# A change to a kernel

A Trainium2 kernel in Tile. Each change is traced through the code before it is run; then its result is given, and at the end why.

## The reference

~~~python
import math
import jax, jax.numpy as jnp
from jax import lax
import numpy as np
D_MODEL = 1024
BATCH = 1
SEQ = 1024
DEPTH = 1
PLE_DIM = 256
NORM_EPS = 1e-6
S5_WIDTH = 512
S5_GROUP = 16
S5_GROUPS = S5_WIDTH // S5_GROUP
S5_STATE = 64
S5_DT_MIN = 1e-3
S5_DT_MAX = 1e-1
LRU_WIDTH = 1280
LRU_HEADS = 10
LRU_HEAD_DIM = LRU_WIDTH // LRU_HEADS
LRU_C = 8.0
CONV_WIDTH = 4
IN_SPLITS = (
    S5_WIDTH,
    2 * S5_WIDTH,
    2 * S5_WIDTH + LRU_WIDTH,
    2 * S5_WIDTH + 2 * LRU_WIDTH,
    2 * S5_WIDTH + 2 * LRU_WIDTH + D_MODEL,
)
IN_COLS = 2 * S5_WIDTH + 2 * LRU_WIDTH + 2 * D_MODEL
kernel_name = 'hybrid_s5_rglru_gated_parallel'
def rms_norm(x, g):
    xf = x.astype(jnp.float32)
    y = xf * lax.rsqrt(jnp.mean(xf * xf, axis=-1, keepdims=True) + NORM_EPS)
    return (y * g.astype(jnp.float32)).astype(x.dtype)
def _linear_combine(e1, e2):
    a1, b1 = e1
    a2, b2 = e2
    return (a1 * a2, a2 * b1 + b2)
def s5_ssm(u, a_re, a_im, log_dt, b_re, b_im, c_re, c_im, d_skip):
    f32 = jnp.float32
    bsz, seqlen, _ = u.shape
    uf = u.astype(f32)
    ug = uf.reshape(bsz, seqlen, S5_GROUPS, S5_GROUP)
    lam = lax.complex(a_re.astype(f32), a_im.astype(f32))
    dt = jnp.exp(log_dt.astype(f32))[:, None]
    a_bar = jnp.exp(lam * dt)
    zoh = (a_bar - 1.0) / lam
    b = lax.complex(b_re.astype(f32), b_im.astype(f32))
    b_bar = zoh[..., None] * b
    bu = lax.complex(jnp.einsum('blgc,gnc->lbgn', ug, jnp.real(b_bar)),
                     jnp.einsum('blgc,gnc->lbgn', ug, jnp.imag(b_bar)))
    a_seq = jnp.broadcast_to(a_bar[None, None], (seqlen, 1, S5_GROUPS, S5_STATE))
    _, states = lax.associative_scan(_linear_combine, (a_seq, bu), axis=0)
    y = (jnp.einsum('lbgn,gcn->blgc', jnp.real(states), c_re.astype(f32))
         - jnp.einsum('lbgn,gcn->blgc', jnp.imag(states), c_im.astype(f32)))
    y = y.reshape(bsz, seqlen, S5_WIDTH) + d_skip.astype(f32) * uf
    return y.astype(u.dtype)
def causal_depthwise_conv(x, w, b):
    y = lax.conv_general_dilated(
        x, w[:, None, :].astype(x.dtype), window_strides=(1,),
        padding=[(CONV_WIDTH - 1, 0)],
        dimension_numbers=('NWC', 'WIO', 'NWC'),
        feature_group_count=x.shape[-1])
    return y + b
def rg_lru(x, w_a, b_a, w_x, b_x, lam):
    f32 = jnp.float32
    bsz, seqlen, _ = x.shape
    xf = x.astype(f32)
    xh = xf.reshape(bsz, seqlen, LRU_HEADS, LRU_HEAD_DIM)
    r = jax.nn.sigmoid(jnp.einsum('blhi,hij->blhj', xh, w_a.astype(f32)).reshape(bsz, seqlen, LRU_WIDTH)
                       + b_a.astype(f32))
    i = jax.nn.sigmoid(jnp.einsum('blhi,hij->blhj', xh, w_x.astype(f32)).reshape(bsz, seqlen, LRU_WIDTH)
                       + b_x.astype(f32))
    log_a = -LRU_C * r * jax.nn.softplus(-lam.astype(f32))
    a = jnp.exp(log_a)
    mult = jnp.sqrt(-jnp.expm1(2.0 * log_a))
    _, h = lax.associative_scan(_linear_combine, (a, mult * (i * xf)), axis=1)
    return h.astype(x.dtype)
def setup_inputs(seed: int = 0) -> dict:
    key = jax.random.key(seed)
    ks = jax.random.split(key, 32)
    f32 = jnp.float32
    def nrm(k, shape, scale):
        return jax.random.normal(k, shape, f32) * scale
    L, D, G, N, C, HD = DEPTH, D_MODEL, S5_GROUPS, S5_STATE, S5_GROUP, LRU_HEAD_DIM
    x = nrm(ks[0], (BATCH, SEQ, D), 1.0)
    p = nrm(ks[1], (DEPTH, BATCH, SEQ, PLE_DIM), 1.0)
    g_pre = 1.0 + nrm(ks[2], (L, D), 0.05)
    w_in = nrm(ks[3], (L, D, IN_COLS), D ** -0.5)
    s5_a_re = -0.5 + nrm(ks[4], (L, G, N), 0.01)
    s5_a_im = math.pi * jnp.arange(N, dtype=f32)[None, None, :] + nrm(ks[5], (L, G, N), 0.01)
    s5_log_dt = jax.random.uniform(ks[6], (L, G), f32, math.log(S5_DT_MIN), math.log(S5_DT_MAX))
    s5_b_re = nrm(ks[7], (L, G, N, C), C ** -0.5)
    s5_b_im = nrm(ks[8], (L, G, N, C), C ** -0.5)
    s5_c_re = nrm(ks[9], (L, G, C, N), N ** -0.5)
    s5_c_im = nrm(ks[10], (L, G, C, N), N ** -0.5)
    s5_d = nrm(ks[11], (L, S5_WIDTH), 1.0)
    w_glu = nrm(ks[12], (L, S5_WIDTH, 2 * S5_WIDTH), S5_WIDTH ** -0.5)
    w_bs = nrm(ks[13], (L, S5_WIDTH, D), S5_WIDTH ** -0.5)
    conv_w = nrm(ks[14], (L, CONV_WIDTH, LRU_WIDTH), CONV_WIDTH ** -0.5)
    conv_b = nrm(ks[15], (L, LRU_WIDTH), 0.01)
    lru_w_a = nrm(ks[16], (L, LRU_HEADS, HD, HD), HD ** -0.5)
    lru_b_a = nrm(ks[17], (L, LRU_WIDTH), 0.01)
    lru_w_x = nrm(ks[18], (L, LRU_HEADS, HD, HD), HD ** -0.5)
    lru_b_x = nrm(ks[19], (L, LRU_WIDTH), 0.01)
    a_c = jax.random.uniform(ks[20], (L, LRU_WIDTH), f32, 0.9, 0.999)
    sig = a_c ** (1.0 / LRU_C)
    lru_lambda = jnp.log(sig) - jnp.log1p(-sig)
    w_bl = nrm(ks[21], (L, LRU_WIDTH, D), LRU_WIDTH ** -0.5)
    w_out = nrm(ks[22], (L, D, D), D ** -0.5)
    g_post = 1.0 + nrm(ks[23], (L, D), 0.05)
    w_ple = nrm(ks[24], (L, PLE_DIM, D), PLE_DIM ** -0.5)
    w_ple_gate = nrm(ks[25], (L, D, D), D ** -0.5)
    return {
        'x': x, 'p': p, 'g_pre': g_pre, 'w_in': w_in,
        's5_a_re': s5_a_re, 's5_a_im': s5_a_im, 's5_log_dt': s5_log_dt,
        's5_b_re': s5_b_re, 's5_b_im': s5_b_im, 's5_c_re': s5_c_re, 's5_c_im': s5_c_im,
        's5_d': s5_d, 'w_glu': w_glu, 'w_bs': w_bs,
        'conv_w': conv_w, 'conv_b': conv_b,
        'lru_w_a': lru_w_a, 'lru_b_a': lru_b_a, 'lru_w_x': lru_w_x, 'lru_b_x': lru_b_x,
        'lru_lambda': lru_lambda, 'w_bl': w_bl, 'w_out': w_out, 'g_post': g_post,
        'w_ple': w_ple, 'w_ple_gate': w_ple_gate,
    }
def reference(x, p, g_pre, w_in, s5_a_re, s5_a_im, s5_log_dt, s5_b_re, s5_b_im,
              s5_c_re, s5_c_im, s5_d, w_glu, w_bs, conv_w, conv_b,
              lru_w_a, lru_b_a, lru_w_x, lru_b_x, lru_lambda, w_bl, w_out, g_post,
              w_ple, w_ple_gate):
    for i in range(DEPTH):
        h = rms_norm(x, g_pre[i])
        proj = h @ w_in[i]
        s5_x, s5_g, lru_x, lru_g, gate_s, gate_l = jnp.split(proj, IN_SPLITS, axis=-1)
        y_s = s5_ssm(s5_x, s5_a_re[i], s5_a_im[i], s5_log_dt[i], s5_b_re[i], s5_b_im[i],
                     s5_c_re[i], s5_c_im[i], s5_d[i])
        glu_a, glu_b = jnp.split(jax.nn.gelu(y_s) @ w_glu[i], 2, axis=-1)
        y_s = glu_a * jax.nn.sigmoid(glu_b) * jax.nn.silu(s5_g)
        z_s = y_s @ w_bs[i]
        c = causal_depthwise_conv(lru_x, conv_w[i], conv_b[i])
        y_l = rg_lru(c, lru_w_a[i], lru_b_a[i], lru_w_x[i], lru_b_x[i], lru_lambda[i])
        z_l = (y_l * jax.nn.silu(lru_g)) @ w_bl[i]
        merged = jax.nn.sigmoid(gate_s) * z_s + jax.nn.sigmoid(gate_l) * z_l
        x = x + rms_norm(merged @ w_out[i], g_post[i])
        x = x + (p[i] @ w_ple[i]) * jax.nn.sigmoid(x @ w_ple_gate[i])
    return x
_drawn_inputs = setup_inputs
def setup_inputs(seed=0):
    import zlib
    import numpy as np
    out = dict(_drawn_inputs(seed))
    spreads = {}
    factors = {'s5_a_re': 200.0,
     'lru_b_a': 40.976,
     'lru_b_x': 25.912,
     's5_a_im': 29.096,
     's5_log_dt': 31.104,
     's5_b_re': 40.144,
     's5_b_im': 40.672,
     's5_c_re': 40.568,
     's5_c_im': 39.968}
    for name, (base, spread) in spreads.items():
        noise = np.random.default_rng([zlib.crc32(name.encode()), seed]).standard_normal(out[name].shape)
        drawn = base * np.exp(spread * noise) if base else spread * noise
        out[name] = __import__('jax').numpy.asarray(drawn.astype(out[name].dtype))
    for name, factor in factors.items():
        out[name] = (out[name] * factor).astype(out[name].dtype)
    return out
~~~

## The kernel

This version passes the check below. Parts that the changes do not touch are left out, as marked.

~~~python
import math
from contextlib import ExitStack
import concourse.bass as bass
import concourse.tile as tile
from concourse import mybir
from concourse._compat import with_exitstack
from concourse.masks import make_identity
F32 = mybir.dt.float32
F32R = mybir.dt.float32r
I32 = mybir.dt.int32
AF = mybir.ActivationFunctionType
ALU = mybir.AluOpType
PSUM = bass.MemoryType.PSUM
DRAM = bass.MemoryType.DRAM
P = 128
NT = 1024
HT = 512
ND = 8
NS = 4
NL = 10
EPS = 1e-6
MAGIC = 12582912.0
# ... lines 23 to 25 left out
TWO_PI = (6.28125, 0.0019340515136718750, 1.2552365660667419e-06, -4.6957524e-10)
CPAR = (("g_pre", 8), ("g_post", 8), ("lam", 10), ("b_a", 10), ("b_x", 10), ("conv_b", 10), ("conv_w", 40))
SPAR = (("a_re", 48), ("a_im", 48), ("log_dt", 48), ("d_skip", 32), ("b", 1024), ("c", 1024))
PARTS = ("A11", "S2", "A12", "S3", "S1", "A22", "S4")
PARTS_EARLY_12 = ("A11", "S2", "A12", "S1", "S3", "S4", "A22")
def weight_plan():
    blocks, quads = [], []
    def chunk(names):
        first = len(blocks)
        blocks.extend(names)
        return (first, len(names))
    def cut(c):
        for o in range(0, c[1], 4):
            quads.append(("plain", c, o, min(4, c[1] - o)))
    def col(name, m, ks):
        return [(name, k, m) for k in ks]
    def plain(names):
        for o in range(0, len(names), 8):
            cut(chunk(names[o:o + 8]))
    def pairs(name, rows, nk, gates=None, parts=PARTS):
        h = nk // 2
        lo, hi = range(h), range(h, nk)
        c0 = chunk([b for ks in (lo, hi) for r in rows for b in col(name, r[0], ks)])
        c1 = chunk([b for ks in (lo, hi) for r in rows for b in col(name, r[1], ks)])
        for n, part in enumerate(parts):
            quads.append((part, c0, c1, 4))
            if n == 0 and gates is not None:
                plain([("w_a", gates, 0), ("w_x", gates, 0)])
# ... lines 54 to 58 left out
    for m in (36, 38, 40, 42, 28, 30, 32, 34, 4):
        pairs("w_in", [(m, m + 1)], ND)
    for m in range(NL):
        pairs("w_in", [(8 + m, 18 + m)], ND, m - 1 if m else None, PARTS_EARLY_12)
    pairs("w_in", [(6, 7)], ND, NL - 1)
    for d in range(ND):
        if d == 3:
# ... lines 66 to 75 left out
    def outs(m, ks):
        cut(chunk(col("w_out", m, ks) + col("w_out", m + 2, ks)))
# ... lines 78 to 80 left out
    for m in range(0, ND, 2):
        c0, c1 = (chunk(col("w_out", m + i, range(ND))) for i in range(2))
        quads.extend((part, c0, c1, 4) for part in ("O2", "S3", "S1", "O4" if m else "S4"))
    for m, ks in ((1, hi), (5, hi), (4, hi)):
        outs(m, ks)
    cs = [chunk(col("w_ple_gate", m, range(ND))) for m in range(ND)]
    for h in range(2):
        if not h:
            for ks in (lo, hi):
                cut(chunk(col("w_ple_gate", 0, ks) + col("w_ple_gate", 1, ks)))
        for c in cs[0 if h else 2:]:
            cut(c)
    return blocks, quads
BLOCKS, QUADS = weight_plan()
FIRST = {"A11": 6, "O2": 3}
class Weights:
    RING = 6
    RAW = 4
    def __init__(self, ctx, tc, src):
        self.nc = tc.nc
        self.src = src
        self.rawp = ctx.enter_context(tc.tile_pool(name="wraw", bufs=self.RAW))
        self.tmp = ctx.enter_context(tc.tile_pool(name="wtmp", bufs=1))
        self.ring = ctx.enter_context(tc.tile_pool(name="wring", bufs=self.RING))
# ... lines 105 to 112 left out
    def load(self, c):
        if c[1] == 2:
            t = self.tmp.tile([P, 2 * P], F32, tag="rawg", name=f"wraw{self.loads}")
        else:
            t = self.rawp.tile([P, 8 * P], F32, tag="raw", name=f"wraw{self.loads}")
        self.loads += 1
        self.nc.sync.dma_start(t[:, :c[1] * P], self.src[:, c[0] * P:(c[0] + c[1]) * P])
        return t
    def fetch(self, upto):
        while self.fetched <= min(upto, len(QUADS) - 1):
            q = QUADS[self.fetched]
            need = 2 if q[0] in FIRST else 1 if q[0] == "plain" and q[2] == 0 else 0
            small = need == 1 and q[1][1] == 2
            live = self.live[small] = [i for i in self.live[small] if i >= len(self.done)]
            if need + len(live) > (1 if small else self.RAW):
                return
            if need:
                last = self.fetched + (FIRST[q[0]] if need == 2 else 1 if q[1][1] > 4 else 0)
                last += q[0] == "A11" and self.fetched + 1 < len(QUADS) and QUADS[self.fetched + 1][0] == "plain"
                live += [last] * need
# ... lines 133 to 136 left out
    def sum(self, upto):
        G = self.nc.gpsimd
        while len(self.ready) <= min(upto, len(QUADS) - 1):
# ... lines 140 to 145 left out
            def add(name, a, b, op, into=None):
                if into is None:
                    s[name] = self.tmp.tile([P, HT], F32, tag=name, name=f"w{name}_{i}")
                else:
                    s[name] = s[into]
                G.tensor_tensor(s[name], s[a], s[b], op)
# ... lines 152 to 166 left out
    def make(self, upto):
        nc = self.nc
        while len(self.done) <= min(upto, len(QUADS) - 1):
# ... lines 170 to 172 left out
            t = self.ring.tile([P, 2, 4, P], F32R, tag="q", name=f"wq{i}")
            hi = t[:, 0].rearrange("p b m -> p (b m)")[:, :n * P]
            lo = t[:, 1].rearrange("p b m -> p (b m)")[:, :n * P]
            nc.scalar.activation(hi, src, AF.Copy)
            eng = nc.vector if QUADS[i][0] == "O4" else nc.gpsimd
            eng.tensor_tensor(lo, src, hi.bitcast(F32), ALU.subtract)
            self.done.append(t)
    def next(self):
        self.make(self.pos)
        t = self.done[self.pos]
        n = QUADS[self.pos][3]
        self.pos += 1
        return [(t[:, 0, b, :], t[:, 1, b, :]) for b in range(n)]
    def ahead(self, held=1):
        n = self.pos + self.RING - 1 - held
        self.make(n)
        self.fetch(n + 8)
        self.sum(n + 2)
# ... lines 191 to 200 left out
):
    nc = tc.nc
    V, S, G, T = nc.vector, nc.scalar, nc.gpsimd, nc.tensor
    const = ctx.enter_context(tc.tile_pool(name="const", bufs=1))
    dram = ctx.enter_context(tc.tile_pool(name="dram", bufs=1, space=DRAM))
    pp = ctx.enter_context(tc.tile_pool(name="pp", bufs=6, space=PSUM))
    px = ctx.enter_context(tc.tile_pool(name="px", bufs=2, space=PSUM))
    W = Weights(ctx, tc, w)
    pages = ctx.enter_context(tc.tile_pool(name="pages", bufs=1))
    page_pool = {i: pages for i in range(14)}
    def page(i, name, dt=F32R):
        return page_pool[i].tile([P, 2 * NT], dt, tag=f"pg{i}", name=name)
    ple_d = dram.tile([ND, P, NT], F32, name="ple_d")
    sgl_d = dram.tile([ND, P, NT], F32, name="sgl_d")
    sgs_d = dram.tile([ND, P, NT], F32, name="sgs_d")
    sil_d = dram.tile([NS, P, NT], F32, name="sil_d")
    ms_d = dram.tile([ND, P, NT], F32, name="ms_d")
    yl_d = dram.tile([NL, P, NT], F32, name="yl_d")
    u_d = dram.tile([NS, 8, 16, 8, P], F32, name="u_d")
    y_d = dram.tile([NS, 8, 16, 8, P], F32, name="y_d")
    def cst(shape, name, value=None, dt=F32):
        t = const.tile(shape, dt, name=name)
        if value is not None:
            V.memset(t, value)
        return t
# ... lines 226 to 229 left out
    cp_t = cst([P, sum(n for _, n in CPAR)], "cp_t")
    sp8 = cst([P, NL], "sp8")
    nsp8 = cst([P, NL], "nsp8")
    cp = {}
    o = 0
# ... lines 235 to 239 left out
    HALF = [slice(0, HT), slice(HT, NT)]
    def split(hi, lo, src, eng=None):
        S.activation(hi, src, AF.Copy)
        (eng or V).tensor_tensor(lo, src, hi.bitcast(F32), ALU.subtract)
    def three(ps, wb, xb, start, stop, more=False):
        (wh, wl), (xh, xl) = wb, xb
        T.matmul(ps, wh, xh, start=start, stop=False, skip_group_check=more)
        T.matmul(ps, wh, xl, start=False, stop=False, skip_group_check=more)
        T.matmul(ps, wl, xh, start=False, stop=stop, skip_group_check=more)
    def bank(name):
        return pp.tile([P, HT], F32, tag="pp", name=name)
    bg = []
    def tick():
        for g in list(bg):
            if next(g, bg) is bg:
                bg.remove(g)
    def drain():
        while bg:
            tick()
# ... lines 259 to 287 left out
    def strassen(ops, kh, npr, pool, name, dest, done, early_12=False, post=lambda: None):
        rng = range(npr)
        def run(op, banks, start):
            W.ahead()
            q = W.next()
            for i in rng:
                for k in range(kh):
                    three(banks[i], q[i * kh + k], ops[op](k), start and k == 0, k == kh - 1, not start)
            tick()
        def banks(n):
            return [bank(f"{name}{n}{i}") for i in rng]
        xs = banks("X")
        run("B11", xs, True)
        u2 = pool if isinstance(pool, list) else [
            pool.tile([P, HT], F32, tag=f"u2{i}", name=f"{name}u2{i}", bufs=1) for i in rng]
# ... lines 303 to 318 left out
        for n, (op, bs, _, _) in enumerate(mid):
            run(op, bs, True)
            for i in rng:
                V.tensor_tensor(c22[i], c22[i] if n else u2[i], bs[i], ALU.add)
                if n:
                    done(i, "22", c22[i])
            post()
        for n, (_, bs, which, op) in enumerate(mid):
            run(op, bs, False)
            for i in rng:
                c = dest(i, which)
                c = u2[i] if n and c is None else c
                V.tensor_tensor(c, u2[i], bs[i], ALU.add)
                done(i, which, c)
            post()
    def build_ops(q, ops, lo_eng):
        q11, q12, q21, q22 = q
        split(*ops["B11"], q11, lo_eng())
        split(*ops["B22"], q22, lo_eng())
        yield
        V.tensor_tensor(q11, q12, q11, ALU.subtract)
        V.tensor_tensor(q12, q22, q12, ALU.subtract)
        V.tensor_tensor(q22, q22, q11, ALU.subtract)
        split(*ops["T2"], q22, lo_eng())
        yield
        split(*ops["B21"], q21, lo_eng())
        V.tensor_tensor(q21, q21, q22, ALU.subtract)
        split(*ops["T3"], q12, lo_eng())
        yield
        split(*ops["T1"], q11, lo_eng())
        split(*ops["T4"], q21, lo_eng())
        yield
    def tok_rstd(v, ssq, n, name, res, diag):
        nch = n // P
        ps = px.tile([P, HT], F32, tag="px", name=f"pst_{name}")
# ... lines 354 to 366 left out
        for h in range(n // HT):
            pb = px.tile([P, HT], F32, tag="px", name=f"psb_{name}_{h}")
# ... lines 369 to 408 left out
    def weave(*gens):
        gens = list(gens)
        while gens:
            for g in list(gens):
                if next(g, weave) is weave:
                    gens.remove(g)
            yield
    def quarter(t):
        return t.rearrange("p (k n) -> p k n", n=HT)
    tc.swap_default_side()
    u2x = ExitStack()
    u2p = u2x.enter_context(tc.tile_pool(name="u2p", bufs=1))
    s5x = ExitStack()
    sk = s5x.enter_context(tc.tile_pool(name="sk", bufs=1))
    pctx = ExitStack()
    prob = pctx.enter_context(tc.tile_pool(name="prob", bufs=1))
    pro = pctx.enter_context(tc.tile_pool(name="pro", bufs=1))
    x_half = [pool.tile([P, 4, NT], F32, name=f"xt{i}") for i, pool in enumerate((pro, prob))]
    def xt(k, s=slice(0, NT)):
        return x_half[k // 4][:, k % 4, s]
    def two_rows(i, name, dt=F32):
        return page(i, name, dt).rearrange("p (k n) -> p k n", k=2)
# ... lines 431 to 436 left out
    NPAR = sum(n for _, n in SPAR)
    NPT = NPAR - 2048
    pt = scratch[:, :NPT]
    braw = page(7, "braw", F32)
    ET = mybir.EngineType
    ctx.enter_context(tc.manual_schedule(engines={ET.PE, ET.DVE, ET.Activation, ET.Pool}))
    sgn = sk.tile([P, 1], F32, name="sgn")
    bb = sk.tile([P, 2, 512], F32, name="bb")
    d_skip = sk.tile([16, 32], F32, name="d_skip")
    r8 = sk.tile([P, 16], F32, name="r8")
    sinp = sk.tile([P, 160], F32, name="sinp")
    cosp = sk.tile([P, 160], F32, name="cosp")
    pw = sk.tile([P, 2, 9, 32], F32, name="pw")
    toep = sk.tile([P, 4, P], F32, name="toep")
    tq = sk.tile([P, 4, 32], F32, name="tq")
# ... lines 452 to 454 left out
    def load_x(ks):
        for k in ks:
            nc.sync.dma_start(xt(k), x[k * P:(k + 1) * P, :])
    W.fetch(0)
    for k in range(2):
        for h in range(2):
            nc.sync.dma_start(pf[:, k, HALF[h]], p[k * P:(k + 1) * P, HALF[h]])
    nc.sync.dma_start(cp_t, cpar)
    nc.sync.dma_start(pt, spar[:, :NPT])
# ... lines 464 to 472 left out
    for k in range(2):
        for h in range(2):
            split(p_hi[:, k, HALF[h]], p_lo[:, k, HALF[h]], pf[:, k, HALF[h]])
    W.make(1)
    W.fetch(7)
    def g32(t):
        return t.rearrange("p (g c) -> p g c", g=32)
# ... lines 480 to 484 left out
        def take(n):
            used[0] += n
            assert used[0] <= 2 * NT
            return scratch[:, used[0] - n:used[0]]
# ... lines 489 to 496 left out
        ex1, _ = yield from pexp(take, ex_in, 58)
# ... lines 498 to 523 left out
        def magnitude():
            mg_in = take(48)
            V.tensor_tensor(mg_in, pv["a_re"], dt, ALU.mult)
            yield
            V.tensor_scalar(mg_in[:, 32:48], mg_in[:, 32:48], 8.0, None, ALU.mult)
            yield
            ex2.extend((yield from pexp(take, mg_in, 48)))
# ... lines 531 to 591 left out
        def wide(t, sign):
            if sign:
                s_ = take(32)
                G.tensor_tensor(s_, t, sgn.to_broadcast([P, 32]), ALU.mult)
                t = s_
            return t.unsqueeze(2).to_broadcast([P, 32, 16])
# ... lines 598 to 610 left out
    def prep_steps(n):
        for _ in range(n):
            next(prep, None)
    def prep_exp(n):
        for _ in range(n):
            if not seen:
                seen.extend(["exp"] * (next(prep) == "exp"))
    def prep_until(mark):
        while next(prep, mark) != mark:
            pass
    prep_exp(24)
    def square(k):
        sq = sqs[k % 2][:, k // 2 % 2] if k else ssq
        if k == 1:
            G.tensor_tensor(sq, xt(k), xt(k), ALU.mult)
        else:
            S.activation(sq, xt(k), AF.Square)
        if k:
            for h in range(2) if k == ND - 1 else (slice(None),):
                s = HALF[h] if k == ND - 1 else h
                V.tensor_tensor(ssq[:, s], ssq[:, s], sq[:, s], ALU.add)
                if k < 7:
                    prep_exp(3)
    rb = []
    stats = tok_rstd(pro.tile([P, 4 * ND], F32, name="rs_pre"), ssq, NT, "pre", rb, sdp[:, 1])
    squares = {0: (0,), 1: (1, 2), 2: (3,), 3: (4, 5), 4: (6, 7)}
    for m in range(ND):
        if m % 2 == 0:
            wb = W.next()
        if m == 7:
            prep_exp(100)
            next(stats)
        ps = plain(2, lambda k, h: (p_hi[:, k, HALF[h]], p_lo[:, k, HALF[h]]), f"ple{m}",
                   wblocks=wb[2 * (m % 2):2 * (m % 2) + 2])
        for k in squares.get(m, ()):
# ... lines 646 to 649 left out
        for h in range(2):
            S.activation(sb[:, HALF[h]], ps[h], AF.Copy)
        nc.sync.dma_start(ple_d[m], sb)
        if m in (2, 3, 5, 6):
# ... lines 654 to 656 left out
    for _ in stats:
# ... lines 658 to 660 left out
    def hplain(k, h):
        hi, lo = hq[f"B{1 + k // 4}{1 + h}"]
        return hi[:, k % 4, :], lo[:, k % 4, :]
    def h_hi(k):
        for h in range(2):
            xs = xt(k, HALF[h])
            V.scalar_tensor_tensor(xs, xs, gpre[:, k:k + 1], rb[h], ALU.mult, ALU.mult)
            S.activation(hplain(k, h)[0], xs, AF.Copy)
    def h_build(k):
        if k == 0:
            h_hi(0)
        elif 0 < k < ND - 1:
            h_hi(k + 1)
        for h in range(2):
            hi, lo = hplain(k, h)
            (G if h and k in (2,3,4,) else V).tensor_tensor(lo, xt(k, HALF[h]), hi.bitcast(F32), ALU.subtract)
        if k <= 0:
            h_hi(k + 1)
        if k == ND - 1:
            prep_until("den")
    def u_out(m, ps, tile):
        for h in range(2):
            up = tile(h).rearrange("p (j k) -> p j k", j=8)
            S.activation(up.rearrange("p j k -> p k j"), ps[h].rearrange("p (k j) -> p k j", j=8), AF.Copy)
            nc.sync.dma_start(
                u_d[m].rearrange("g c j k -> (g c) j k")[:, :, 64 * h:64 * h + 64], up)
# ... lines 687 to 689 left out
    def t_sum(k):
        q11, q12, q21, q22 = (xt(4 * (a // 2) + k, HALF[a % 2]) for a in range(4))
        V.tensor_tensor(q11, q12, q11, ALU.subtract)
        V.tensor_tensor(q12, q22, q12, ALU.subtract)
        V.tensor_tensor(q22, q22, q11, ALU.subtract)
        V.tensor_tensor(q21, q21, q22, ALU.subtract)
    def t_split(n, i0, a):
        hops[n] = [quarter(page(i0 + j, f"h{n}{j}")) for j in range(2)]
        for k in range(4):
            split(hops[n][0][:, k, :], hops[n][1][:, k, :], xt(4 * (a // 2) + k, HALF[a % 2]))
    def t_build():
        t_sum(0)
# ... lines 702 to 710 left out
        for _ in prep:
# ... lines 712 to 721 left out
    u_out(2, u2, lambda h: pro.tile([P, HT], F32, tag=f"up{h}", name=f"up{h}"))
# ... lines 723 to 725 left out
    ev = s5x.enter_context(tc.tile_pool(name="ev", bufs=2))
    wk = s5x.enter_context(tc.tile_pool(name="wk", bufs=1))
    cc = wk.tile([P, 2, 512], F32, tag="cc", name="cc")
# ... lines 729 to 732 left out
    s5 = {}
    def s5_table(hb):
        i0 = 2 * hb
        tt = wk.tile([P, 2, 2, P], F32, tag="tt", name=f"tt{hb}", bufs=2)
        s5["tt", hb] = tt
        sb = wk.tile([P, 2, 2, 64], F32, tag="sb", name=f"sb{hb}")
        V.memset(tt[:, 0, :, 0:1], 1.0)
        V.memset(tt[:, 1, :, 0:1], 0.0)
        for m in range(7):
            n = 1 << m
            er = cosv[:, m + 1, i0:i0 + 2].unsqueeze(1).unsqueeze(3).to_broadcast([P, 2, 2, n])
            ei = sinv[:, m + 1, i0:i0 + 2].unsqueeze(1).unsqueeze(3).to_broadcast([P, 2, 2, n])
            src = tt[:, :, :, 0:n]
            dst = tt[:, :, :, n:2 * n]
            V.tensor_tensor(dst, src, er, ALU.mult)
            V.tensor_tensor(sb[:, :, :, :n], src, ei, ALU.mult)
            V.tensor_tensor(dst[:, 0], dst[:, 0], sb[:, 1, :, :n], ALU.subtract)
            V.tensor_tensor(dst[:, 1], dst[:, 1], sb[:, 0, :, :n], ALU.add)
            if m >= 3:
                yield
    def powers(t, hb, sl):
        return t[:, sl, 4 * hb:4 * hb + 4].rearrange("p d g -> p g d").unsqueeze(3)
    def s5_out_weights(hb):
        if hb == 0:
            G.tensor_tensor(cc[:, 0], cc[:, 0], sgn.to_broadcast([P, 512]), ALU.mult)
        ca = wk.tile([P, 4, 9, 16], F32, tag="ca", name=f"ca{hb}", bufs=2)
        s5["ca", hb] = ca
        t9 = wk.tile([P, 576], F32, tag="kt", name=f"t9_{hb}").rearrange("p (g d c) -> p g d c", g=4, d=9)
        pr, pi = (powers(t, hb, slice(0, 9)).to_broadcast([P, 4, 9, 16]) for t in (pw_r, pw_i))
        c1, c2 = (t[:, 4 * hb:4 * hb + 4, :].unsqueeze(2).to_broadcast([P, 4, 9, 16]) for t in (c_1, c_2))
        G.tensor_tensor(ca, pr, c1, ALU.mult)
        G.tensor_tensor(t9, pi, c2, ALU.mult)
        G.tensor_tensor(ca, ca, t9, ALU.subtract)
    def s5_main(hb, table, before):
        b, i0, g0 = hb // 2, 2 * hb, 4 * (hb % 2)
        ta = wk.tile([P, 2, 2, P], F32, tag="ta", name=f"ta{hb}")
        tb = wk.tile([P, 2, 2, P], F32, tag="tb", name=f"tb{hb}")
        tt = s5["tt", hb]
        ca = s5["ca", hb]
        wt, wu = (t.rearrange("p r i n -> p (r i) n").rearrange("p g (c j) -> p g c j", j=8) for t in (ta, tb))
        qr, qi = (t[:, 7::-1, 4 * hb:4 * hb + 4].rearrange("p d g -> p g d").unsqueeze(2).to_broadcast([P, 4, 16, 8])
                  for t in (pw_r, pw_i))
        b1, b2 = (t[:, 4 * hb:4 * hb + 4, :].unsqueeze(3).to_broadcast([P, 4, 16, 8]) for t in (bb_1, bb_2))
        V.tensor_tensor(wt, qr, b1, ALU.mult)
        V.tensor_tensor(wu, qi, b2, ALU.mult)
        V.tensor_tensor(wt, wt, wu, ALU.subtract)
        dec = wk.tile([P, 2, P], F32, tag="dec", name=f"dec{hb}")
        V.tensor_copy(dec, r8[:, i0:i0 + 2].unsqueeze(2).to_broadcast([P, 2, P]))
        V.memset(dec[:, :, 0:1], 0.0)
        dd = wk.tile([16, 4, 16], F32, tag="dd", name=f"dd{hb}")
        G.tensor_tensor(
            dd, ident[:16, :16].unsqueeze(1).to_broadcast([16, 4, 16]),
            d_skip[:, 4 * hb:4 * hb + 4].unsqueeze(2).to_broadcast([16, 4, 16]), ALU.mult)
        yield
        before()
        U = wk.tile([P, 4, P], F32, tag="U", name=f"U{hb}")
        nc.sync.dma_start(U, u_d[b][g0:g0 + 4].rearrange("g c j k -> (c j) g k"))
        ps = px.tile([P, HT], F32, tag="px", name=f"pwin{hb}")
        for g in range(4):
            T.transpose(ps[:, g * P:(g + 1) * P], wt[:, g].rearrange("p c j -> p (c j)"), ident)
        win = wk.tile([P, 4, P], F32, tag="win", name=f"win{hb}")
        S.activation(win.rearrange("p g n -> p (g n)"), ps, AF.Copy)
        yield
        kt = wk.tile([P, 576], F32, tag="kt", name=f"kt{hb}")[:16, :HT].rearrange("p (g m) -> p g m", g=4)
        ps = px.tile([P, HT], F32, tag="px", name=f"pkt{hb}")
        for g in range(4):
            T.matmul(ps[:16, g * P:(g + 1) * P], bb_1[:, 4 * hb + g, :],
                     ca[:, g, 0:8, :].rearrange("p d c -> p (d c)"), start=True, stop=True)
        S.activation(kt.rearrange("p g m -> p (g m)"), ps[:16, :], AF.Copy)
        V.tensor_tensor(kt[:, :, 0:16], kt[:, :, 0:16], dd, ALU.add)
        for j in range(8):
            nc.sync.dma_start(toep[j::8, :, 16 * j:P], kt[:, :, 0:P - 16 * j])
        yield
        pin = px.tile([P, 2, 2, P], F32, tag="px", name=f"pin{hb}")
        for g in range(4):
            T.matmul(pin[:, g // 2, g % 2, :], win[:, g, :], U[:, g, :], start=True, stop=True)
        next(table, None)
        yield
        pq = wk.tile([P, 4, P], F32, tag="win", name=f"pq{hb}").rearrange("p (r i) n -> p r i n", r=2)
        for g2 in range(2):
            for r in range(2):
                S.activation(pq[64 * g2:64 * g2 + 64, r], pin[64 * r:64 * r + 64, :, g2, :], AF.Copy)
        q = wk.tile([P, 2, 2, P], F32, tag="q", name=f"q{hb}")
        cosb = tt[:, 0].unsqueeze(1).to_broadcast([P, 2, 2, P])
        sinb = tt[:, 1].unsqueeze(1).to_broadcast([P, 2, 2, P])
        V.tensor_tensor(ta, pq, cosb, ALU.mult)
        V.tensor_tensor(tb, pq, sinb, ALU.mult)
        V.tensor_tensor(q[:, 0], ta[:, 0], tb[:, 1], ALU.add)
        V.tensor_tensor(q[:, 1], ta[:, 1], tb[:, 0], ALU.subtract)
        if hb < 7:
            s5_out_weights(hb + 1)
        yield
        for r in range(2):
            qf = q[:, r].rearrange("p i k -> p (i k)")
            V.tensor_tensor_scan(qf, dec.rearrange("p i k -> p (i k)"), qf, 0.0, ALU.mult, ALU.add)
        next(table, None)
        e = P - 1
        V.tensor_tensor(ta, q, cosb, ALU.mult)
        V.tensor_tensor(tb, q, sinb, ALU.mult)
        yield
        V.memset(q[:, :, :, 0:1], 0.0)
        for g2 in range(2):
            s = slice(64 * g2, 64 * g2 + 64)
            V.tensor_tensor(q[:64, :, g2, 1:], ta[s, 0, :, :e], tb[s, 1, :, :e], ALU.subtract)
            V.tensor_tensor(q[64:, :, g2, 1:], ta[s, 1, :, :e], tb[s, 0, :, :e], ALU.add)
        next(table, None)
        yield
        def finish():
            for _ in table:
                pass
            ysb = wk.tile([P, 4, P], F32, tag="ysb", name=f"ysb{hb}")
            ps = px.tile([P, HT], F32, tag="px", name=f"py{hb}")
            for g in range(4):
                o_ = ps[:, g * P:(g + 1) * P]
                T.matmul(o_, toep[:, g, :], U[:, g, :], start=True, stop=False)
                T.matmul(o_, ca[:, g, 1:9, :].rearrange("p d c -> p (d c)"), q[:, g // 2, g % 2, :],
                         start=False, stop=True)
            S.activation(ysb.rearrange("p g k -> p (g k)"), ps, AF.Gelu_apprx_tanh)
            nc.sync.dma_start(y_d[b][:, :, g0:g0 + 4].rearrange("j c g k -> (j c) g k"), ysb)
        return finish
    def s5_all():
        yield from s5_table(0)
        s5_out_weights(0)
        before = lambda: None
        for hb in range(8):
            before = yield from s5_main(hb, s5_table(hb + 1) if hb < 7 else iter(()), before)
        yield
        before()
    def ev_tile(name):
        return ev.tile([P, HT], F32, tag="c", name=name, bufs=4)
    def light(wm, m, dst, silu, pool, tmp):
        def dest(i, which):
            return tmp(f"c{which}_{wm}")
        def done(i, which, c):
            row, h = m + int(which[0]) - 1, int(which[1]) - 1
            t = c
            if which == "11" or silu:
                t = tmp(f"sg{which}_{wm}")
            S.activation(t, c, AF.Sigmoid)
            if silu:
                V.tensor_tensor(t, t, c, ALU.mult)
            nc.sync.dma_start(dst[row][:, HALF[h]], t)
        strassen(hop, 4, 1, u2p, f"L{wm}", dest, done)
    def u_last():
        u_out(3, u3, lambda h: ev_tile(f"up3{h}"))
        yield
    bg.append(u_last())
    bg.append(s5_all())
    for m in range(0, ND, 2):
        light(36 + m, m, sgl_d, False, ev, ev_tile)
    for m in range(0, ND, 2):
        light(28 + m, m, sgs_d, False, ev, ev_tile)
    light(4, 0, sil_d, True, ev, ev_tile)
    drain()
    s5x.close()
    lctx = ExitStack()
    l1 = lctx.enter_context(tc.tile_pool(name="l1", bufs=1))
    def lru_pair(m):
        xp = l1.tile([P, NT + 3], F32, tag="xp", name=f"xp{m}")
        c = l1.tile([P, NT], F32, tag="c", name=f"c{m}", bufs=2)
        g = l1.tile([P, NT], F32, tag="g", name=f"g{m}", bufs=2)
        w_ = [conv_w[:, 4 * m + j:4 * m + j + 1] for j in range(4)]
        def taps(h, js):
            cs = c[:, HALF[h]]
            for j in js:
                xs = xp[:, h * HT + j:h * HT + j + HT]
                if j == 3:
                    V.tensor_scalar(cs, xs, w_[3], conv_b[:, m:m + 1], ALU.mult, ALU.add)
                else:
                    V.scalar_tensor_tensor(cs, xs, w_[j], cs, ALU.mult, ALU.add)
        def dest(i, which):
            if which == "12":
                return xp[:, 3 + HT:]
            return g[:, HALF[int(which[1]) - 1]]
        def done(i, which, v):
            if which == "11":
                V.memset(xp[:, 0:3], 0.0)
                S.activation(xp[:, 3:3 + HT], v, AF.Copy)
                bg.append(lru_rest(m, taps, c, g))
            elif which == "12":
                taps(1, (3, 0, 1, 2))
        strassen(hop, 4, 1, u2p, f"R{m}", dest, done, True)
    def lru_rest(m, taps, c, g):
        taps(0, (3, 0))
        yield
        taps(0, (1, 2))
        yield
        chl = [l1.tile([P, 2, HT], F32R, tag=f"chl{h}", name=f"chl{m}{h}") for h in range(2)]
        split(chl[0][:, 0], chl[0][:, 1], c[:, HALF[0]])
        yield
        yield
        r = l1.tile([P, NT], F32, tag="r", name=f"r{m}")
        i = l1.tile([P, NT], F32, tag="i", name=f"i{m}")
        wb = W.next()
        def gates(h):
            for t, b, bias in ((r, wb[0], b_a), (i, wb[1], b_x)):
                ps = px.tile([P, HT], F32, tag="px", name=f"pg{m}{h}")
                three(ps, b, (chl[h][:, 0], chl[h][:, 1]), True, True)
                S.activation(t[:, HALF[h]], ps, AF.Sigmoid, bias=bias[:, m:m + 1])
        gates(0)
        split(chl[1][:, 0], chl[1][:, 1], c[:, HALF[1]])
        yield
        ta = l1.tile([P, NT], F32, tag="ta", name=f"lta{m}")
        sq = l1.tile([P, NT], F32, tag="sq", name=f"sq{m}")
        gates(1)
        S.activation(sq, g, AF.Sigmoid)
        yield
        S.activation(ta, r, AF.Tanh, scale=sp8[:, m:m + 1])
        V.tensor_tensor(i, i, c, ALU.mult)
        V.tensor_tensor(g, g, sq, ALU.mult)
        yield
        S.activation(r, r, AF.Exp, scale=nsp8[:, m:m + 1])
        yield
        S.activation(sq, r, AF.Square)
        yield
        V.scalar_tensor_tensor(ta, sq, 1.0, ta, ALU.add, ALU.mult)
        S.activation(ta, ta, AF.Sqrt)
        V.tensor_tensor(i, i, ta, ALU.mult)
        V.tensor_tensor_scan(sq, r, i, 0.0, ALU.mult, ALU.add)
        for _ in range(3 if m < NL - 1 else 1):
            yield
        V.tensor_tensor(g, sq, g, ALU.mult)
        nc.sync.dma_start(yl_d[m], g)
    for m in range(NL):
        lru_pair(m)
    def op_pages(names, idx):
        t = {n: page(i, f"{names}{n}").rearrange("p (s k n) -> p s k n", s=2, k=2)
             for n, i in zip(("B11", "T2", "B21", "T3", "T1", "T4", "B22"), idx)}
        return t, {n: (lambda k, v=v: (v[:, 0, k, :], v[:, 1, k, :])) for n, v in t.items()}
    gops = {}
    gel = []
    def gel_load():
        for i in range(2):
            gel.append(page(i, f"gel{i}", F32).rearrange("p (k j c) -> p k j c", k=2, j=8))
        for b in range(NS):
            for g in range(8):
                nc.sync.dma_start(gel[b // 2][16 * g:16 * g + 16, b % 2], y_d[b][:, :, g].rearrange("j c k -> c j k"))
    yl = [None] * NL
    def yl_page(m):
        t = page(2 + m, f"yl{m}", F32).rearrange("p (s n) -> p s n", s=2)
        nc.sync.dma_start(t[:, 1], yl_d[m])
        yl[m] = t.bitcast(F32R)
        return t
    def yl_split(m, t):
        if m in (2, 6, 8):
            S.activation(yl[m][:, 0], t[:, 1], AF.Copy)
        else:
            V.tensor_copy(yl[m][:, 0], t[:, 1])
        (G if m in (2,) else V).tensor_tensor(yl[m][:, 1], t[:, 1], t[:, 0], ALU.subtract)
    def yl_make():
        ts = []
        for pages_, splits in ((0, 0), (2, 0), (4, 0), (6, 1), (8, 2), (9, 3), (10, 4), (10, 7), (10, 8), (10, 10)):
            while len(ts) < pages_:
                ts.append(yl_page(len(ts)))
            if splits == 4:
                gel_load()
            while yl_done[0] < splits:
                yl_split(yl_done[0], ts[yl_done[0]])
                yl_done[0] += 1
            yield
    yl_done = [0]
    ylg = yl_make()
    bg.append(ylg)
    spare = []
    for tag, nb in (("xp", 1), ("c", 2)):
        t = l1.tile([P, NT + 3 if tag == "xp" else NT], F32, tag=tag, name=f"spare_{tag}", bufs=nb)
        spare += [t[:, HALF[0]], t[:, HALF[1]]]
    def spare_tile(name):
        spare.append(spare.pop(0))
        return spare[-1]
    light(6, 2, sil_d, True, l1, spare_tile)
    for gen in [g for g in bg if g is not ylg]:
        for _ in gen:
            pass
        bg.remove(gen)
    lctx.close()
    u2x.close()
    rp = ctx.enter_context(tc.tile_pool(name="rp", bufs=1))
    page_pool.update({i: rp for i in (14, 15, 16, 17, 18)})
    h2 = ctx.enter_context(tc.tile_pool(name="h2", bufs=1))
    def gel_build():
        while ylg in bg:
            yield
        gt, gop = op_pages("ge", range(12, 19))
        gops.update(gop)
        gq = [gel[a // 2][:, :, :, 64 * (a % 2):64 * (a % 2) + 64].rearrange("p k j c -> p k c j")
              for a in range(4)]
        yield from build_ops(
            gq, {n: [v[:, s].rearrange("p k (c j) -> p k c j", j=8) for s in range(2)] for n, v in gt.items()},
            iter((V, G, V, V, V, V, V)).__next__)
    def ylr(k, h):
        return yl[k][:, 0, HALF[h]], yl[k][:, 1, HALF[h]]
    def bl(ds):
        gs = {}
        for d in ds:
            for h in range(2):
                gs[d, h] = h2.tile([P, HT], F32, tag=f"g{d % 2}{h}", name=f"blg{d}{h}")
                nc.sync.dma_start(gs[d, h], sgl_d[d][:, HALF[h]])
        ps = two(NL, ylr, "bl") if len(ds) > 1 else [plain(NL, ylr, f"bl{ds[0]}")]
        for t, d in enumerate(ds):
            for h in range(2):
                V.tensor_tensor(gs[d, h], gs[d, h], ps[t][h], ALU.mult)
                nc.sync.dma_start(ms_d[d][:, HALF[h]], gs[d, h])
    bg.append(gel_build())
    bl((0, 1))
    bl((2,))
    drain()
    ysf = [page(i, f"ysf{i}", F32).rearrange("p (k n) -> p k n", k=2) for i in range(2)]
    for js, kk in (((0, 2), 0), ((1, 3), 1)):
        for i in range(2):
            nc.sync.dma_start(ysf[i][:, kk, :], sil_d[js[i]])
    et = quarter(page(11, "et", F32))
    ec = [h2.tile([P, HT], F32, tag=f"g0{i}", name=f"ec{i}") for i in range(2)]
    def glu(kk):
        def dest(i, which):
            return {"12": None, "22": ec[i], "21": et[:, 2 + i, :]}[which]
        def done(i, which, v):
            y = ysf[i][:, kk, HALF[int(which[1]) - 1]]
            if which[0] == "1":
                t = et[:, 2 + i, :]
                S.activation(t, v, AF.Sigmoid)
                V.tensor_tensor(y, y, t, ALU.mult)
            if which == "21":
                V.tensor_tensor(y, y, v, ALU.mult)
            elif which == "12":
                V.tensor_tensor(y, y, ec[i], ALU.mult)
        strassen(gops, 2, 2, [et[:, i, :] for i in range(2)], f"E{kk}", dest, done)
    glu(0)
    glu(1)
    yt, yop = op_pages("ys", range(12, 19))
    def ys_build():
        t = yl_page(NL - 1)
        yield
        yl_split(NL - 1, t)
        for kk in range(2):
            yield from build_ops([ysf[a // 2][:, kk, HALF[a % 2]] for a in range(4)],
                                 {n: [v[:, s, kk, :] for s in range(2)] for n, v in yt.items()}, lambda: V)
    bg.append(ys_build())
    for d in range(3, ND):
        bl((d,))
    drain()
    mpg = ((7, 8, 12, 13), (14, 15, 16, 17))
    def quads8(idx, name):
        t = [[quarter(page(idx[2 * s + q], f"{name}{s}{q}")) for q in range(2)] for s in range(2)]
        return lambda s, k: t[s][k // 4][:, k % 4, :]
    mg = {q: quarter(page(i, f"mg{q}", F32)) for q, i in ((11, 3), (21, 4), (12, 5), (22, 6))}
    mop = {}
    def op(name, i):
        mop[name] = [quarter(page(i + s, f"m{name}{s}")) for s in range(2)]
    def lagged(lo, src, hi, eng=None, copy=False):
        if copy:
            V.tensor_copy(hi, src)
        else:
            S.activation(hi, src, AF.Copy)
        late.append((eng or V, lo, src, hi))
        flush(1)
    def flush(n=0):
        while len(late) > n:
            eng, lo, src, hi = late.pop(0)
            eng.tensor_tensor(lo, src, hi.bitcast(F32), ALU.subtract)
    def op_split(name, k, src, copy=False):
        lagged(mop[name][1][:, k, :], src, mop[name][0][:, k, :], V, copy)
    op("B11", 7)
    op("B21", 9)
    gsp = [quarter(page(i, f"gsp{i}", F32)) for i in (0, 11)]
    mlp = quarter(page(1, "mlp", F32))
    ftp = quarter(page(2, "ftp", F32))
    slot = [0, 0]
    todo, late, mls = [], [], []
    def prefetch():
        while len(mls) < min(len(todo), 3):
            _, _, row, h = todo[len(mls)]
            slot[1] += 1
            ml = mlp[:, slot[1] % 4, :]
            nc.sync.dma_start(ml, ms_d[row][:, HALF[h]])
            mls.append(ml)
    def merge(n):
        for _ in range(min(n, len(todo))):
            g, v, row, h = todo.pop(0)
            ml = mls.pop(0)
            prefetch()
            if v is not None:
                V.tensor_tensor(g, g, v, ALU.mult)
            m_ = mg[10 * (1 + row // 4) + 1 + h][:, row % 4, :]
            (G if row % 4 == 1 else V).tensor_tensor(m_, g, ml, ALU.add)
            if h:
                continue
            op_split(f"B{1 + row // 4}1", row % 4, m_)
    for d in range(0, ND, 4):
        def dest(i, which, d=d):
            return None if which == "12" else ftp[:, 2 * int(which[1]) - 2 + i, :]
        def done(i, which, v, d=d):
            row, h = d + 2 * i + int(which[0]) - 1, int(which[1]) - 1
            n = slot[0] = slot[0] + 1
            g = gsp[n // 4 % 2][:, n % 4, :]
            nc.sync.dma_start(g, sgs_d[row][:, HALF[h]])
            if which == "11":
                V.tensor_tensor(g, g, v, ALU.mult)
                v = None
            todo.append((g, v, row, h))
            prefetch()
        u2 = [h2.tile([P, HT], F32, tag=f"g{d // 4}{i}", name=f"Fu{i}{d}") for i in range(2)]
        strassen(yop, 2, 2, u2, f"F{d}", dest, done, post=lambda: merge(1 + len(todo) // 4))
    x1p = []
    def x1(k, h):
        return x1p[k // 2][:, k % 2, HALF[h]]
    def out_ops():
        merge(len(todo))
        yield
        tmp = quarter(page(1, "mtmp", F32))
        op("T2", 12)
        op("T3", 14)
        for k in range(4):
            q11, q12, q22 = (mg[q][:, k, :] for q in (11, 12, 22))
            V.tensor_tensor(q11, q12, q11, ALU.subtract)
            G.tensor_tensor(q12, q22, q12, ALU.subtract)
            V.tensor_tensor(tmp[:, k, :], q22, q11, ALU.subtract)
            op_split("T2", k, tmp[:, k, :])
            if k % 2:
                yield
# ... lines 1153 to 1164 left out
    def last_op():
        op("T4", 12)
        for k in range(4):
            op_split("T4", k, mg[21][:, k, :])
            if k % 2:
                yield
        flush()
        for i in (3, 4, 5, 6):
            x1p.append(page(i, f"x1{i}", F32).rearrange("p (k n) -> p k n", k=2))
        for k in range(ND):
            nc.sync.dma_start(x1p[k // 2][:, k % 2], x[k * P:(k + 1) * P, :])
    bg.append(out_ops())
    mix = {1: [None] * 2, 0: [None] * 2}
    sq = [h2.tile([P, HT], F32, tag=f"g{i}0", name=f"sq{i}") for i in range(2)]
    ssq = [h2.tile([P, HT], F32, tag=f"g{i}1", name=f"ssq{i}") for i in range(2)]
    counts, pending = [0, 0], [[], []]
    def mixt(row, h):
        if mix[h][row // 4] is None:
            mix[h][row // 4] = quarter(page(((0, 2), (18, 11))[h][row // 4], f"mix{h}{row // 4}", F32))
        return mix[h][row // 4][:, row % 4, :]
    def square(h, src):
        n = counts[h]
        counts[h] += 1
        if n == 0:
            S.activation(ssq[h], src, AF.Square)
        else:
            add_square(h)
            S.activation(sq[n % 2], src, AF.Square)
            pending[h].append(sq[n % 2])
    def add_square(h):
        for t in pending[h]:
            V.tensor_tensor(ssq[h], ssq[h], t, ALU.add)
        pending[h].clear()
    def product(ps, name, start):
        W.ahead()
        hi, lo = mop[name]
        for k, wb in enumerate(W.next()):
            three(ps, wb, (hi[:, k, :], lo[:, k, :]), start and k == 0, k == 3, not start)
        tick()
# ... lines 1204 to 1236 left out
    def post_half(h):
# ... lines 1238 to 1248 left out
        for _ in st:
# ... lines 1250 to 1252 left out
        for k in range(ND):
            mk = mixt(k, h)
            V.tensor_tensor(mk, mk, rb, ALU.mult)
            V.scalar_tensor_tensor(x1(k, h), mk, gpost[:, k:k + 1], x1(k, h), ALU.mult, ALU.add)
            lagged(hl(1, k), x1(k, h), hl(0, k), G if k % 2 else V)
            if k == ND - 1:
                flush()
            yield
    def gate_half(h, hl):
        def rhs(k, _):
            return hl(0, k), hl(1, k)
# ... lines 1264 to 1273 left out
        for m in range(ND):
            pl = plp[:, m % 4, :]
            nc.sync.dma_start(pl, ple_d[m][:, HALF[h]])
            ps = first.get(m) or plain(ND, rhs, f"pg{h}{m}", (h,))[h]
            sb = sbp[:, m % 4, :]
            S.activation(sb, ps, AF.Sigmoid)
            V.tensor_tensor(sb, sb, pl, ALU.mult)
            V.tensor_tensor(sb, sb, x1(m, h), ALU.add)
            nc.sync.dma_start(out[m * P:(m + 1) * P, HALF[h]], sb)
    dg = quarter(page(1, "diags", F32))
    bg.append(post_half(1))
# ... lines 1285 to 1295 left out
def kernel(**inputs):
# ... lines 1297 to 1300 left out
    def cols(v):
        return v.reshape(-1, P).T
    blocks = []
    for nm, k, m in BLOCKS:
        if nm in ("w_a", "w_x"):
            blocks.append(a["lru_" + nm][0, k])
        else:
            blocks.append(a[nm][0, k * P:(k + 1) * P, m * P:(m + 1) * P])
    def states(v):
        return np.concatenate([np.tile(v.T, (2, 1)), v.reshape(16, P).T], axis=1)
    def stacked(re, im):
        def rows(t):
            return t.transpose(1, 0, 2).reshape(64, 512)
        return np.concatenate([np.concatenate([rows(t) for t in (re, im)]),
                               np.concatenate([rows(t) for t in (im, re)])], axis=1)
    v = {
# ... lines 1317 to 1321 left out
        "conv_b": cols(a["conv_b"][0]),
        "conv_w": a["conv_w"][0].reshape(4, NL, P).transpose(2, 1, 0).reshape(P, NL * 4),
        "a_re": states(a["s5_a_re"][0]),
        "a_im": states(a["s5_a_im"][0]),
        "log_dt": states(np.repeat(a["s5_log_dt"][0][:, None], 64, axis=1)),
        "d_skip": np.tile(a["s5_d"][0].reshape(32, 16).T, (8, 1)),
# ... lines 1328 to 1339 left out
    aps = [
        nc.dram_tensor(n, t.shape, mybir.dt.from_np(t.dtype), kind="ExternalInput").ap()
        for n, t in arrays.items()
    ]
    aps.append(nc.dram_tensor("out_t", (NT, NT), F32, kind="ExternalOutput").ap())
# ... lines 1345 to 1349 left out
~~~

## The check

Each version is built for the chip and then run in the instruction-level simulator with its race detector on. The run must end, and the outputs must be finite and agree with the reference within bounds. A version can fail by a data race, a semaphore race, a deadlock, NaN or inf, wrong values, a read of memory that it has not written, or a refusal by the build. The simulator fills memory that was never written with NaN and refuses most reads of bytes that still belong to an earlier tile. Tile gives a tile its slot at its first write; tiles of one tag take their slots in the order in which the code first writes them, while other ready work may be reordered; a deadlock over slots is found when the kernel is built.

## Change 1, to the kernel above

~~~diff
--- before.py
+++ after.py
@@ -932,6 +932,7 @@
         gates(0)
         split(chl[1][:, 0], chl[1][:, 1], c[:, HALF[1]])
         yield
+        yield
         ta = l1.tile([P, NT], F32, tag="ta", name=f"lta{m}")
         sq = l1.tile([P, NT], F32, tag="sq", name=f"sq{m}")
         gates(1)
@@ -949,7 +950,7 @@
         S.activation(ta, ta, AF.Sqrt)
         V.tensor_tensor(i, i, ta, ALU.mult)
         V.tensor_tensor_scan(sq, r, i, 0.0, ALU.mult, ALU.add)
-        for _ in range(3 if m < NL - 1 else 1):
+        for _ in range(2 if m < NL - 1 else 1):
             yield
         V.tensor_tensor(g, sq, g, ALU.mult)
         nc.sync.dma_start(yl_d[m], g)
~~~

### Trace

1. The diff, both hunks in `lru_rest`.
- Hunk 1 adds one `yield` after `split(chl[1]...)`. Everything from `ta = l1.tile(...)` and `gates(1)` to the scan is traced one `tick()` later. It touches l1 tags ta, sq, r, i, g, c, chl1, px tag px and the wring tile held in `wb`.
- Hunk 2 cuts the trailing yields from 3 to 2 for m < 9 and keeps 1 for m = 9. It touches `g`, `sq` and `yl_d[m]`.
- No instruction, operand, shape or pool is added. Only trace order moves.

2. Tick numbers, with tick k running the code up to yield k.
- Before: taps 1, 2; split chl0 3; idle 4; `W.next`, gates(0), split chl1 5; gates(1) 6; tanh 7; exp 8; square 9; sqrt and scan 10.
- Before, final `g` multiply and `yl_d` DMA: tick 13 for m < 9, tick 11 for m = 9.
- After: ticks 1 to 5 unchanged; idle 6; gates(1) 7; tanh 8; exp 9; square 10; scan 11.
- After, final: tick 13 for m < 9 (unchanged), tick 12 for m = 9 (one later).

3. Ticks per strassen. There is one `tick()` per `run`, and seven parts per pair. Lines 303 to 318 are left out, so the tick of `done("11")` is not printed. The offset is the same for each `lru_pair`, so lru_rest(m+1) tick k equals lru_rest(m) tick k+7.

4. Are the bufs=1 tags still released before the next generator writes them?
- r and i: m+1 first writes them at its tick 5, which is tick 12 of m. The last read by m is the scan, now tick 11. One tick of margin remains.
- ta and sq: m+1 writes them at its tick 7, which is tick 14 of m. The last `sq` read is tick 13, so the gap widens.
- chl1: read by gates(1) at tick 7 and rewritten at tick 12. chl0 is unaffected.
- c (bufs=2): the last read `i*c` is at tick 8. Tile c(m+2) is first written by taps at tick 15, or by `taps(1)` in strassen m+2, both later.
- g (bufs=2): its last access stays at tick 13 for m < 9.

5. Does the held weight tile `wb` survive one more tick? gates(1) reads `wb` after two further `run` calls instead of one.
- Let the gate quad be j, so `pos` = j+1 after `W.next()` at tick 5.
- Next run: `ahead()` makes n = j+1+6-1-1 = j+5, and `next` moves `pos` to j+2. Tick 6 follows, where gates(1) used to be traced.
- The run after: `ahead()` makes n = j+2+4 = j+6. Then `next` takes j+2, its matmuls are traced, and tick 7 now traces gates(1).
- Ring tag q has `bufs=6`. Tiles j to j+5 are all live at that point: j awaits gates(1), and j+2 to j+5 are unread. Tile j+1 was fully read by the previous run.

6. Correction to the framing of step 5: the question is which slot j+6 takes. Tile allocates slots from a free pool once a tile's accessors are done, not by a fixed index modulo 6.
- Live tiles when `make(j+6)` is traced: j, j+2, j+3, j+4, j+5, which is five.
- Tile j+1's readers are PE matmuls traced earlier, so its slot is released without needing gates(1). Tile j+6 makes six live tiles.
- The next `make(j+7)` comes after tick 7, when j is released.
- If the slot were instead bound to j's, the ACT `activation(hi, src, Copy)` for j+6 would wait on the gates(1) matmuls. Those need `chl[1]` (ACT and DVE, tick 5, earlier) and a px slot (freed by the gates(0) sigmoids, earlier), so the first three matmuls could run.
- The second `three` in gates(1) needs the other px slot, also freed earlier. Both finish with no later ACT work, and j releases. The cycle does not close in that case either, provided PE reaches them.
- PE first runs the quad j+2 matmuls. Their bank needs an ACT copy traced earlier, which does not depend on j+6. ACT stalls briefly, and GpSimd's `lo` for j+6 waits with it.

7. Weight order. `W.next()` stays at tick 5, so the quad sequence against `weight_plan` is unchanged.

8. m = 9, whose final tick is now 12. lru_rest(9) starts inside R9 and continues through `light(6, ...)`. It is appended to `bg` before `ylg`.
- The loop `for gen in [g for g in bg if g is not ylg]` finishes it if ticks run out.
- `ylg` loads page index 9 at its 7th step (`(10, 4)`), the 7th tick of light(6). By then `yl_d[9]` must have been written in trace order.
- That needs at least 5 ticks left in R9 after `done("11")`, where 4 sufficed before. Gates for 9 are consumed after A11 of pair (6,7): light's first tick equals lru tick 5, so R9 supplies 4 ticks.
- Light tick 7 is then lru tick 11. The old write landed exactly there, just before `ylg` ran in the same tick.
- The new write is at tick 12, in the drain loop, after `nc.sync.dma_start(t[:, 1], yl_d[9])` has been traced.

9. Weighing. The load of `yl_d[9]` now precedes its only write in trace order, so it reads unwritten DRAM, and the write waits behind it. This holds on every schedule. A ring deadlock at build looks closed by step 6. The forecast is an unwritten read, with NaN as the alternative symptom.

Verdict before the run: it reads memory that it has not written, or goes out of bounds (chance of passing: 4 in 100).

### Result

The version produced NaN or inf.

~~~text
NonfiniteError: yl_d_83 has 131072 nan elements, 100%
~~~

## Trying a fix

Step 8 found this fault. The 131072 NaN elements of `yl_d` are one full row, 128 by 1024. The repair must trace the write of `yl_d[9]` by tick 11; dropping the last trailing yield does so and keeps the later `gates(1)`.

~~~diff
--- before.py
+++ after.py
@@ -951,5 +951,5 @@
         V.tensor_tensor(i, i, ta, ALU.mult)
         V.tensor_tensor_scan(sq, r, i, 0.0, ALU.mult, ALU.add)
-        for _ in range(2 if m < NL - 1 else 1):
+        for _ in range(2 if m < NL - 1 else 0):
             yield
         V.tensor_tensor(g, sq, g, ALU.mult)
~~~

For m = 9 the scan, the final multiply and the store now share tick 11, which is the seventh tick of `light(6, ...)`. `lru_rest(9)` stands before `ylg` in `bg`, so the store is traced before the load. Rows 0 to 8 keep tick 13. No tile or byte is added. The remaining risk is a fault after the NaN read, such as an ordering problem with the held weight tile; the build already accepted that order. Chance of passing: 94 in 100.

The patched version passed the check.

The run confirms that head 9's store, now at tick 11, reaches `yl_d[9]` before the load; the patched version was not run on a chip. The patch cures the fault and keeps the later `gates(1)`. It gives up the one `yield` between head 9's scan and its final multiply. The cause's "must trace the write of `yl_d[9]` by tick 11" is too strong: a later load in `yl_make` would also put the store first.

## Why change 1 failed

The deciding rule comes from the code: `tick()` advances each generator by one `yield`, in `bg` order, and a load depends only on stores traced before it. In the passing kernel head 9's store fell on the tick of the load, and only the place of `lru_rest(9)` before `ylg` protected it. A chip would be harmed: nothing puts the store before this load, so that page holds stale data, though the later reload in `ys_build` is sound.

The trace in hindsight. Step 8 decided it. Two details are false, and neither bears on the result. Step 4 has head m+1 write `ta` at its tick 7, but only `sq` is written there; `ta` is first written by the Tanh at tick 8. Step 5 calls tiles j to j+5 all live, though j+1 had been fully read, which step 6 corrected. Step 3 left the tick of `done("11")` to left-out lines, but step 8 recovered the offset from the gate quad in `weight_plan`. Step 6 rested on left-out lines of `make` and `strassen`; the result settles it, since the build found no deadlock over the weight ring, and the patched version passed with the same later `gates(1)`. Step 9 and the verdict named the wrong symptom first, and the run gave the alternative of step 9: the never-written row of `yl_d`, a float32 DRAM tile, is filled with NaN and is reported as non-finite.

To carry over. When a `yield` is added to a background generator and offset by a count that depends on the index, recount the tick of the final store for the index that the offset skips. Compare it with the tick at which another generator in `bg` loads that buffer.
